# A change to a kernel

A Trainium2 kernel in raw Bass. Each change is traced through the code before it is run; then its result is given, and at the end why.

## The inputs

From the reference program:

~~~python
D_MODEL = 1024
BATCH = 1
SEQ = 256
DEPTH = 2
N_MEM = 256
ATT_GROUPS = ((128, 1), (512, 4), (2048, 16))
N_ATT_GROUPS = len(ATT_GROUPS)
ATT_HEADS = 4
ATT_HEAD_DIM = 128
ATT_WIDTH = ATT_HEADS * ATT_HEAD_DIM
Q_BLOCK = 128
HGRN_EXPAND = 128
HGRN_WIDTH = D_MODEL
HGRN_HEADS = HGRN_WIDTH // HGRN_EXPAND
HGRN_CHUNK = 64
D_FF = 2816
X_HEADS = 4
X_HEAD_DIM = D_MODEL // X_HEADS
ROPE_THETA = 10000.0
EPS = 1e-6
IN_SIZES = (N_ATT_GROUPS * ATT_WIDTH,) * 3 + (HGRN_WIDTH,) * 4 + (D_MODEL,) * 2
N_IN = sum(IN_SIZES)
HEAD_DIM = 64
D_MIX = D_MODEL
N_HEADS_A = 4
N_HEADS_B = 4
N_HEADS_C = D_MIX // HEAD_DIM - N_HEADS_A - N_HEADS_B
ROPE_DIM = HEAD_DIM // 4
ROPE_THETA_2 = 500000.0
MOBA_BLOCK = 256
MOBA_TOPK = 3
DSA_TOPK = 256
IDX_HEADS = 8
IDX_DIM = 64
N_MOD = 9
RMS_EPS = 1e-6
NEG = -1e30
D_IN = sum(SPLIT_SIZES)
_drawn_inputs = setup_inputs
def setup_inputs(seed=0):
    out = dict(first_inputs(seed))
    for name, value in second_inputs(seed + 1).items():
        if name != "x":
            out[name + "_2"] = value
    return out
def setup_inputs(seed=0):
    import zlib
    import numpy as np
    out = dict(_drawn_inputs(seed))
    spreads = {}
    factors = {'ffn1_norm': 3.086,
     'hgrn_head_norm': 4.608,
     'xattn_norm': 8.0,
     'mem_norm': 7.478,
     'ffn2_norm': 3.87,
     'qk_g_2': 8.0,
     'out_g_2': 4.01}
    for name, (base, spread) in spreads.items():
        noise = np.random.default_rng([zlib.crc32(name.encode()), seed]).standard_normal(out[name].shape)
        drawn = base * np.exp(spread * noise) if base else spread * noise
        out[name] = __import__('jax').numpy.asarray(drawn.astype(out[name].dtype))
    for name, factor in factors.items():
        out[name] = (out[name] * factor).astype(out[name].dtype)
    return out
~~~

## The kernel

This version passes the check below. Parts that the changes do not touch are left out, as marked.

~~~python
from contextlib import ExitStack
import numpy as np
import concourse.bass as bass
from concourse import mybir
F32 = mybir.dt.float32
F32R = mybir.dt.float32r
BF16 = mybir.dt.bfloat16
I32 = mybir.dt.int32
U8 = mybir.dt.uint8
ACT = mybir.ActivationFunctionType
ALU = mybir.AluOpType
AX = mybir.AxisListType
# ... lines 13 to 16 left out
DEPTH = 2
D_FF = 2816
CHUNKS = D_FF // T
# ... lines 20 to 33 left out
FFN_A = 0
MIX = FFN_A + FFN_TILES
M_I0, M_F, M_Q, M_I1 = MIX, MIX + 2, MIX + 6, MIX + 10
M_QK, M_V = MIX + 12, MIX + 24
M_OG, M_GA, M_GB = MIX + 30, MIX + 34, MIX + 38
M_YB, M_YA = MIX + 42, MIX + 46
M_KV0 = M_YA + 2
M_OUT = M_KV0 + 2
M_KV1 = M_OUT + 4
X_Q = M_KV1 + 2
X_V = X_Q + 4
X_O = X_V + 4
FFN_B = X_O + 4
TILES_1 = FFN_B + FFN_TILES
# ... lines 48 to 56 left out
FFN_C = 0
Z_QI = FFN_C + FFN_TILES
# ... lines 59 to 61 left out
Z_V = Z_A + 2
Z_C = Z_V + 4
Z_O = Z_C + 4
FFN_D = Z_O + 4
TILES_2 = FFN_D + FFN_TILES
TILES = DEPTH * (TILES_1 + TILES_2)
LATE = (6, 8)
def late_tile(p0, j):
    return p0 + 3 * LATE[j] + 4
KEPT = {late_tile(p0, j): j for j in range(len(LATE)) for l in range(DEPTH)
        for p0 in (l * TILES_1 + FFN_A, l * TILES_1 + FFN_B, DEPTH * TILES_1 + l * TILES_2 + FFN_C,
                   DEPTH * TILES_1 + l * TILES_2 + FFN_D)}
def g_slot(i):
    return 2 + LATE.index(i) if i in LATE else i % 2
def tiles_1(l):
    at = l * TILES_1
    return [at + t for t in (FFN_A, MIX, M_F, M_Q, M_I1, M_QK, M_OG, M_YB, M_YA, M_KV0, M_OUT, M_KV1, X_Q, X_V, X_O,
                             FFN_B)]
def tiles_2(l):
    at = DEPTH * TILES_1 + l * TILES_2
    return [at + t for t in (FFN_C, Z_QI, Z_V, Z_O, FFN_D)]
ONE_TOTAL = dict(
    pool_chain=13, merged_hi=2, mem_hi_ready=1, att_hi_ready=8, gu_done=22, silu_done=44, prod_done=44, t_done=24,
# ... lines 85 to 88 left out
    scores_done=8, scores_read=12, max_ready=8, exp_ready=8, probs_ready=8, pt_done=8, pt_ready=8, pv_done=8,
# ... lines 90 to 94 left out
TWO_TOTAL = dict(
    pool_chain=7, gu_done=22, silu_done=44, prod_done=44, t_done=24, ghi_ready=24, g_ready=24, down_done=6, out_done=2,
    x_ready=12, sq_ready=12, var_ready=6, log_done=6, rstd_ready=6, h_scaled=12, xt_done=12, h_hi_ready=12, h_ready=12,
    evac_done=15, rot_done=7, rot_scaled=7, rope_done=7, o_done=8, o_sq=4, o_var=4, o_rstd=4, o_scaled=4,
    o_turned=4, o_hi_ready=4, o_ready=4, scores_done=8, scores_read=8, max_ready=8, exp_ready=8, pt_done=8, pt_ready=8,
    pv_done=8, ada_done=22, head_sq=4, head_ss=4, head_var=4, head_rs=4,
    head_ready=4, ki_ready=1, logit_done=6, relu_ready=6, relu_used=6, z_done=8, zm_ready=8, soft_ready=8,
    l_ready=8, cum_done=8, arg_ready=8, a_ready=8, wi_ready=2,
# ... lines 103 to 119 left out
C_W = C_SIN + T
# ... lines 121 to 130 left out
def program(nc, x_in, mem_t, pos, c_row, gain_rows, stream, ada, vec, con, lmask, out):
    with ExitStack() as ctx:
# ... lines 133 to 182 left out
        con_sb = sb("con_sb", [P, C_W])
# ... lines 184 to 200 left out
        ps = ctx.enter_context(nc.psum_tensor("ps", [P, 8, 512], F32))
# ... lines 202 to 205 left out
        def C(at, n):
            return con_sb[:, at:at + n]
        ident, ones = C(C_ID, P), C(C_ONE, P)
        loaded = [sem(f"slot_loaded{j}") for j in range(RING)]
        ada_loaded = [sem(f"ada_loaded{j}") for j in range(2)]
        first = sem("tile_done")
        s = {"tile_done": first}
        for name in (
            "gu_done", "t_done", "ghi_ready", "g_ready", "out_done", "var_ready", "xt_done", "row_loaded", "rs_ready", "first_row", "row_sent", "mods_ready", "dve_chain", "act_chain", "pool_chain", "w_hi_ready", "w_lo_ready", "merged_hi", "mem_hi_ready", "att_hi_ready", "silu_done", "prod_done", "x_ready", "sq_ready",
# ... lines 215 to 217 left out
            "scores_read", "max_ready", "exp_ready", "probs_ready", "pt_done", "pt_ready", "pv_done",
# ... lines 219 to 221 left out
            "l_ready", "log_done", "h_scaled", "h_hi_ready", "down_done", "mem_loaded", "c_loaded", "con_loaded", "ones_loaded", "con_next",
# ... lines 223 to 226 left out
        S = type("S", (), s)
        base = {}
        def stage(n):
            base.clear()
            for total in (ONE_TOTAL, ONE_TOTAL, FINAL_TOTAL, TWO_TOTAL)[:n]:
                for name, count in total.items():
                    base[s[name].num] = base.get(s[name].num, 0) + count
        def nth(which, count):
            return base.get(which.num, 0) + count
        def hi_of(p):
            return kept_hi[KEPT[p]][:] if p in KEPT else w_hi[:, p % HIGHS, :]
        def lo_of(p):
            return kept_lo[KEPT[p]][:] if p in KEPT else ring_lo[:, p % RING, :]
        def high(act, p):
            if p >= TILES:
                return
            if p >= HIGHS:
                act.wait_ge(S.tile_done, p - HIGHS + 1)
            act.wait_ge(loaded[p % RING], 16 * (p // RING + 1))
            nc.scalar.activation(hi_of(p), ring[:, p % RING, :], ACT.Copy).then_inc(S.w_hi_ready, 1)
        def low(dve, p):
            if p >= TILES:
                return
            dve.wait_ge(S.w_hi_ready, p + 1)
            nc.vector.tensor_tensor(lo_of(p), ring[:, p % RING, :], hi_of(p).bitcast(F32), ALU.subtract).then_inc(S.w_lo_ready, 1)
        def triple(out, w, x, start, stop, group=False):
            for n, (a, b) in enumerate(((w[0], x[0]), (w[0], x[1]), (w[1], x[0]))):
# ... lines 254 to 259 stand in the diff
            return pair[0][:, k, a:b], pair[1][:, k, a:b]
        def project(pe, p, bank, src, inputs=None, middle=None):
            pe.wait_ge(S.w_lo_ready, p + 1)
            for n in range(2):
                if n == 1 and middle:
                    middle()
                for k in range(KD):
                    if inputs is not None and n == 0 and k % 4 == 0:
                        pe.wait_ge(S.h_ready, nth(S.h_ready, inputs + k // 4 + 3))
                    mm = triple(ps[:, bank, n * T:(n + 1) * T], weights(p, k * T + n * P, k * T + (n + 1) * P),
                                both(src, k), k == 0, k == KD - 1)
            mm.then_inc(S.tile_done, 1)
        def project_tok(pe, p, bank, src):
            pe.wait_ge(S.w_lo_ready, p + 1)
            for t in range(2):
                for k in range(KD):
                    mm = triple(ps[:, bank, t * T:(t + 1) * T], both(src, k, t * P, (t + 1) * P),
                                weights(p, k * T, (k + 1) * T), k == 0, k == KD - 1)
            mm.then_inc(S.tile_done, 1)
        def stream_in(sp, first, end):
            for p in range(first, end):
                if p >= RING:
                    sp.wait_ge(S.tile_done, p - RING + 1)
# ... lines 283 to 296 left out
        def h_high(act, n, q, base):
            b, h = q // 2, q % 2
            act.wait_ge(S.xt_done, nth(S.xt_done, 4 * n + q + 1))
            nc.scalar.activation(h_hi[:, 4 * h:4 * h + 4, b * P:(b + 1) * P],
                                 ps[:, base + q, :].rearrange("p (k t) -> p k t", k=4),
# ... lines 302 to 408 left out
        def flip_x(pe, n, b, base):
            for q in (2 * b, 2 * b + 1):
                pe.wait_ge(S.h_scaled, nth(S.h_scaled, 4 * n + q + 1))
                for j in range(4):
                    at = (4 * (q % 2) + j) * P
                    mm = nc.tensor.transpose(ps[:, base + q, j * P:(j + 1) * P], xs[:, b, at:at + P], ident)
                mm.then_inc(S.xt_done, 1)
# ... lines 416 to 423 left out
        def residual(dve, chain, q, bank, scale):
            part = part_of(x, q)
            nc.vector.scalar_tensor_tensor(out=part, in0=ps[:, bank, :], scalar=scale, in1=part,
# ... lines 427 to 441 left out
        def h_low(dve, n, q, base):
# ... lines 443 to 445 left out
            nc.vector.tensor_tensor(h_lo[at], ps[:, base + q, :].rearrange("p (k t) -> p k t", k=4),
# ... lines 447 to 567 left out
        def gate_pair(dve, chain, q, bank, ready):
            ready(q)
            nc.vector.tensor_tensor(part_of(xs, q), ps[:, bank + q, :], row_of(ROW_GATE, q), ALU.mult)
            ready(q + 1)
            chain(nc.vector.tensor_tensor(part_of(xs, q + 1), ps[:, bank + q + 1, :], row_of(ROW_GATE, q + 1),
# ... lines 573 to 575 left out
        def shift_dve(dve, chain, n, p, row_count, bank=None, ready=None, f=None):
            rows_ready(dve, row_count)
            if bank is not None:
# ... lines 579 to 581 left out
            if bank is not None:
                gate_pair(dve, chain, 0, bank, ready)
# ... lines 584 to 591 left out
            if bank is not None:
                gate_pair(dve, chain, 2, bank, ready)
# ... lines 594 to 596 left out
            if bank is not None:
# ... lines 598 to 608 left out
        def shift_z_dve(dve, chain, n, p, row_count, bank, ready, f):
# ... lines 610 to 612 left out
            gate_pair(dve, chain, 0, bank, ready)
# ... lines 614 to 620 left out
            gate_pair(dve, chain, 2, bank, ready)
# ... lines 622 to 636 left out
        def first_pair(pe, p, n, base, banks, done=None):
            pe.wait_ge(S.w_lo_ready, p + 1)
            for b in range(2):
                for k in range(KD):
                    if k % 4 == 0:
                        pe.wait_ge(S.h_ready, nth(S.h_ready, 4 * n + 2 * b + k // 4 + 1))
                    if b == 0 and k == 4:
                        pe.wait_ge(S.w_lo_ready, p + 2)
                    if b == 0 and k == 6:
                        flip_x(pe, n, 1, base)
                    mm = triple(ps[:, banks[b], :], both(h2, k, b * P, (b + 1) * P),
                                weights(p + k // 4, (k % 4) * 512, (k % 4 + 1) * 512), k == 0, k == KD - 1)
                    if b == 1 and k % 4 == 3:
                        mm.then_inc(S.tile_done, 1)
                if b == 0 and done is not None:
                    mm.then_inc(done, 1)
        def half_pair(pe, p, half, banks, src, b, ks=range(4)):
            for k in ks:
                mm = triple(ps[:, banks[b], :], both(src, 4 * half + k, b * P, (b + 1) * P),
                            weights(p, k * 512, (k + 1) * 512), half == 0 and k == 0, half == 1 and k == 3)
            return mm
        def project_half(pe, p, half, banks, src, free):
            pe.wait_ge(S.w_lo_ready, p + 1)
            for b in range(2):
                if half == 0:
# ... lines 662 to 672 stand in the diff
                                weights(p + k // 4, (k % 4) * 512, (k % 4 + 1) * 512), k == 0, k == KD - 1)
                    if b == 1 and k % 4 == 3:
                        mm.then_inc(S.tile_done, 1)
                if b == 0:
                    mm.then_inc(done, 1)
                    if not turn_last:
                        flip_x(pe, n, 1, base)
# ... lines 680 to 685 stand in the diff
            def part(col, half, b):
                pe.wait_ge(S.w_lo_ready, p + 2 * col + half + 1)
                return half_pair(pe, p + 2 * col + half, half, (base + col, base + 2 + col), src, b)
            for half in range(2):
                for j in range(2):
                    if ready is S.att_ready or j == 0:
                        pe.wait_ge(ready, nth(ready, first + (2 * half + j if ready is S.att_ready else half) + 1))
                mm = part(0, half, 0)
                if half == 0:
                    part(0, 0, 1).then_inc(S.tile_done, 1)
            mm.then_inc(S.out_done, 1)
            part(1, 0, 0)
            part(1, 1, 0).then_inc(S.out_done, 1)
            part(0, 1, 1).then_inc(S.tile_done, 1)
            part(1, 0, 1).then_inc(S.tile_done, 1)
            between()
            part(1, 1, 1).then_inc(S.tile_done, 1)
        def out_ready(dve, p, n):
            def wait(q):
                if q < 2:
                    dve.wait_ge(S.out_done, nth(S.out_done, 2 * n + q + 1))
                elif q == 2:
                    dve.wait_ge(S.tile_done, p + 2)
# ... lines 709 to 715 stand in the diff
                                weights(p, k * 512, (k + 1) * 512), half == 0 and k == 0, half == 1 and k == 3)
                return mm
            def flip(i, blocks):
                for b in blocks:
                    pe.wait_ge(S.prod_done, nth(S.prod_done, 2 * (CHUNKS * f + i) + b + 1))
                    for a in range(2):
                        bank = 2 * (i % 2) + (b if i == CHUNKS - 1 else 0)
                        mm = nc.tensor.transpose(ps[:, bank, a * T + b * P:a * T + (b + 1) * P],
                                                 g_f[:, i % 2, b, a * P:(a + 1) * P], ident)
                mm.then_inc(S.t_done, 1)
            def down(i, b, p, hs=(0, 1)):
                for h in hs:
                    for a in range(2):
                        c = a * T + b * P
                        mm = triple(ps[:, 4 + 2 * b + h, :], both((g_hi, g_lo), g_slot(i), c, c + P),
                                    weights(p, a * D + h * 512, a * D + (h + 1) * 512), i == 0 and a == 0,
                                    i == CHUNKS - 1 and a == 1)
# ... lines 733 to 739 stand in the diff
                p = p0 + 3 * i - 1
                if i > 1:
                    pe.wait_ge(S.w_lo_ready, p + 1)
                    for b in range(2):
                        mm = gate_up(i, 0, p, b)
                    mm.then_inc(S.tile_done, 1)
                flip(i - 1, (0, 1))
                pe.wait_ge(S.w_lo_ready, p + 2)
                gate_up(i, 1, p + 1, 0).then_inc(S.gu_done, 1)
                gate_up(i, 1, p + 1, 1).then_inc(S.tile_done, 1)
                pe.wait_ge(S.g_ready, nth(S.g_ready, (CHUNKS + 1) * f + i))
                pe.wait_ge(S.w_lo_ready, p + 3)
                if i == 1 and f == 0 and between:
                    pe.wait_ge(S.mem_var, 1)
                mm = down(i - 1, 0, p + 2)
                if i - 1 not in LATE:
                    mm = down(i - 1, 1, p + 2)
                mm.then_inc(S.tile_done, 1)
            last, p = CHUNKS - 1, p0 + FFN_TILES - 4
            pe.wait_ge(S.w_lo_ready, p + 1)
            for b in range(2):
                mm = gate_up(last, 0, p, b)
# ... lines 762 to 764 left out
            gate_up(last, 1, p + 1, 0).then_inc(S.gu_done, 1)
# ... lines 766 to 771 left out
            down(LATE[0], 1, late_tile(p0, 0))
# ... lines 773 to 775 left out
            down(LATE[1], 1, late_tile(p0, 1))
# ... lines 777 to 779 left out
            if near:
                near()
            down(last, 1, p + 3, (1,)).then_inc(S.tile_done, 1)
            if after:
                after()
        def c_load(pool):
            pool.dma_start(silu_c, c_row.broadcast_to([P, D])).then_inc(S.c_loaded, 16)
        def ada_pool(pool, l, first, done, free, f, row=False, then=None):
            for i in range(PER_FFN):
# ... lines 789 to 794 left out
                else:
                    if i == 4 and then:
                        then()
                    pool.wait_ge(S.ada_done, nth(S.ada_done, done + i - 1))
                pool.dma_start(e_buf[(i + 1) % 2][:].rearrange("p k t -> p (k t)"),
                               ada[l * 2 * PER_FFN + first + i]).then_inc(ada_loaded[(i + done) % 2], 16)
        def ada_product(dve, l, layers, done, i):
            w = e_buf[(i + 1) % 2][:].rearrange("p k t -> p (k t)")
            at = 2 * PER_FFN + 2 * ((2 * layers + 2 * l) * PER_FFN + done + i)
            dve.wait_ge(ada_loaded[(i + done) % 2], l * (16 * PER_FFN) + 16 * (layers * PER_FFN + (done + i) // 2 + 1))
            if i == 0:
                dve.wait_ge(S.silu_row, 1 + l + (layers + done > 0) + (layers > 0) * (1 + (done > 0)))
# ... lines 807 to 820 left out
        def ffn_act(act, p0, f, late, between=None, row=None):
            def silu(i, b):
                if late is not None and i == 0:
                    act.wait_ge(S.rs_ready, 2 * late + b + 1)
                if b == 0:
                    act.wait_ge(S.gu_done, nth(S.gu_done, CHUNKS * f + i + 1))
                else:
                    act.wait_ge(S.tile_done, p0 + (2 if i == 0 else 3 * i + 1))
                nc.scalar.activation(g_f[:, i % 2, b, :], ps[:, 2 * (i % 2) + b, 0:T], ACT.Silu,
                                     scale=1.0 if late is None else rs[:, b:b + 1]).then_inc(S.silu_done, 1)
            def tile_high(t):
                act.wait_ge(S.tile_done, p0 + t + 1)
                high(act, p0 + t + HIGHS)
# ... lines 834 to 836 left out
            if between:
# ... lines 838 to 842 left out
            for i in range(1, CHUNKS):
                if i >= 2:
                    tile_high(3 * i - 2)
                if i == 3 and between:
                    between()
# ... lines 848 to 863 left out
        def ffn_dve(dve, l, layers, p0, f, late, products=True, between=None):
# ... lines 865 to 875 left out
            low(dve, p0 + HIGHS)
# ... lines 877 to 879 left out
            low(dve, p0 + 1 + HIGHS)
            for i in range(1, CHUNKS):
                if i >= 2:
                    low(dve, p0 + 3 * i - 2 + HIGHS)
# ... lines 884 to 886 left out
                if i < CHUNKS - 1:
                    low(dve, p0 + 3 * i - 1 + HIGHS)
                    gated(i, 0)
                    gated(i, 1)
                    low(dve, p0 + 3 * i + HIGHS)
# ... lines 892 to 895 left out
                    if between:
                        between(i)
            last = CHUNKS - 1
            gated(last, 0)
            low(dve, p0 + 3 * last - 1 + HIGHS)
# ... lines 901 to 922 left out
        def first_sp(sp):
            sp.dma_start(con_sb[:, 0:C_BD], con[:, 0:C_BD]).then_inc(S.ones_loaded, 16)
# ... lines 925 to 938 left out
            sp.dma_start(con_sb[:, C_BD:C_W], con[:, C_BD:C_W]).then_inc(S.con_loaded, 16)
# ... lines 940 to 1009 left out
        b_flat = hb[:].rearrange("p k t -> p (k t)")
        hq_flat = hq[:].rearrange("p k t -> p (k t)")
        hi_flat = hi[:].rearrange("p a v -> p (a v)")
        def halves(buf, half):
            v = buf[:].rearrange("p k (g two c) -> p (k g) two c", two=2, c=half)
            return v[:, :, 0, :], v[:, :, 1, :]
        def flipped_block(j):
            return ps[:, 2 + j // 4, (j % 4) * P:(j % 4 + 1) * P] if j < 8 else ps[:, 7, T:T + P]
        def upper(part, half):
            return part.rearrange("p (g two c) -> p g two c", two=2, c=half)[:, :, 1, :]
        def one_pe(pe, l):
            FFN_A, MIX, M_F, M_Q, M_I1, M_QK, M_OG, M_YB, M_YA, M_KV0, M_OUT, M_KV1, X_Q, X_V, X_O, FFN_B = tiles_1(l)
            if l == 0:
                pe.wait_ge(S.ones_loaded, 16)
                flip_x(pe, 0, 0, 4)
            ffn_pe(pe, FFN_A, 0, 0, False, (lambda: mem_pe(pe)) if l == 0 else None, lambda: flip_x(pe, 1, 0, 4))
            if l == 0:
                pe.wait_ge(S.con_loaded, 16)
            first_pair(pe, MIX, 1, 4, (0, 1))
            for n in range(2, 10):
                if n >= 3:
                    pe.wait_ge(S.evac_done, nth(S.evac_done, n - 2))
                project(pe, MIX + n, n % 3, h2)
# ... lines 1033 to 1038 stand in the diff
                for g in range(2):
                    if i >= 1:
                        pe.wait_ge(S.level_used, nth(S.level_used, 2 * (i - 1) + g + 1))
                    for hd in range(4 * g, 4 * g + 4):
                        j = hd % 4
                        if i == 0:
                            mm = nc.tensor.matmul(ps[:, 4 + 2 * g, j * P:(j + 1) * P], sta[:, hd, 0:P],
                                                  mov[:, hd, P:T], start=True, stop=True)
                            continue
                        for t in range(2):
                            at = (j % 2) * T + t * P
                            right, n = mov[:, hd, t * P:(t + 1) * P], P
                            if i < LEVELS:
                                right, n = upper(right, levels[i]), P // 2
                            mm = nc.tensor.matmul(ps[:, 4 + 2 * g + j // 2, at:at + n],
                                                  sta[:, hd, t * P:(t + 1) * P], right, start=True, stop=True)
                    mm.then_inc(S.level_done, 1)
            for i in range(LEVELS + 1):
                for n in (2 * i, 2 * i + 1):
                    pe.wait_ge(S.evac_done, nth(S.evac_done, 12 + n - 2))
                    (project if n < 12 else project_tok)(pe, M_QK + n, (12 + n) % 3, h2)
                if i == LEVELS:
                    pe.wait_ge(S.cumsum_ready, nth(S.cumsum_ready, 4))
# ... lines 1062 to 1067 left out
            for hd in range(HG):
# ... lines 1069 to 1072 left out
                nc.tensor.matmul(o, hi[:, 0, v], a_hg[:, hd, 0:2, :].rearrange("p a t -> p (a t)"),
                                 start=True, stop=False, skip_group_check=True)
                mm = nc.tensor.matmul(o[:, P:T], hi[:, 1, v], a_hg[:, hd, 2, :], start=False, stop=True,
                                      skip_group_check=True)
# ... lines 1077 to 1099 left out
            def flip(hd):
# ... lines 1101 to 1104 left out
                for g in range(NG):
                    for c, at in enumerate((g * P, 3 * P + g * T, 3 * P + g * T + P)):
                        if hd >= 1 and 3 * g + c == 8:
                            pe.wait_ge(S.att_ready, nth(S.att_ready, hd))
                        mm = nc.tensor.transpose(flipped_block(3 * g + c), p[:, at:at + P], ident)
                mm.then_inc(S.pt_done, 1)
            def weigh(hd):
# ... lines 1112 to 1115 left out
                for g in range(NG):
                    v = slice((g * HEADS + hd) * DH, (g * HEADS + hd + 1) * DH)
                    nc.tensor.matmul(o, val[:, 0, v], prob_t[:, g, 0:T], start=(g == 0), stop=False,
                                     skip_group_check=True)
                    mm = nc.tensor.matmul(o[:, P:T], val[:, 1, v], prob_t[:, g, T:T + P], start=False,
                                          stop=(g == NG - 1), skip_group_check=True)
# ... lines 1122 to 1158 left out
            flip_x(pe, 2, 0, 0)
            pe.wait_ge(S.yb_used, nth(S.yb_used, 4))
            project(pe, M_KV1 + 1, 7, (mem_hi, mem_lo), middle=lambda: flip_x(pe, 2, 1, 0))
# ... lines 1162 to 1171 left out
            def x_flip(hd):
# ... lines 1173 to 1175 left out
                for kt in range(2):
                    for t in range(2):
                        mm = nc.tensor.transpose(ps[:, 6 + hd % 2, kt * T + t * P:kt * T + (t + 1) * P],
                                                 prob[hd % 2][:, t * T + kt * P:t * T + (kt + 1) * P], ident)
# ... lines 1180 to 1189 left out
                        c = hd * XHD + dt * P
                        mm = nc.tensor.matmul(ps[:, hd, dt * T:(dt + 1) * T], val[:, kt, c:c + P],
                                              pt[:, (hd % 2) * 512 + kt * T:(hd % 2) * 512 + (kt + 1) * T],
                                              start=(kt == 0), stop=(kt == 1))
                mm.then_inc(S.pv_done, 1)
            project(pe, X_Q, 0, h2, inputs=8)
            project(pe, X_Q + 1, 1, h2)
            x_scores(0)
            project(pe, X_Q + 2, 2, h2)
            x_scores(1)
            x_flip(0)
            project(pe, X_Q + 3, 3, h2)
            x_scores(2)
            x_flip(1)
            x_value(0)
            x_scores(3)
            x_flip(2)
            x_value(1)
            x_weigh(0)
            x_flip(3)
            x_value(2)
            x_weigh(1)
            x_value(3)
# ... lines 1213 to 1219 stand in the diff
                first_act(act)
                act.wait_ge(S.vec_ready, 1)
                mem_act(act)
            ffn_act(act, FFN_A, 0, 2 * l, (lambda: tables_act(act)) if l == 0 else None, 1 if l == 0 else None)
            ln_table()
            last_high(act, 0, 1)
            act.wait_ge(S.ada_done, nth(S.ada_done, PER_FFN - 1))
            mix_act(act, 1, FFN_A + FFN_TILES - 2)
            def evac(p, out, bank, func=ACT.Copy, scale=1.0, then=None):
                act.wait_ge(S.tile_done, p + 1)
                src = ps[:, bank, :]
                if len(out.shape) == 3:
                    src = src.rearrange("p (a t) -> p a t", a=2)
                nc.scalar.activation(out, src, func, scale=scale).then_inc(S.evac_done, 1)
                if then:
                    then()
                high(act, p + HIGHS)
            def evac_pair(p, out, banks):
                act.wait_ge(S.tile_done, p + 2)
                for b in range(2):
                    nc.scalar.activation(out[:, b, :], ps[:, banks[b], :], ACT.Copy).then_inc(S.evac_done, 1)
                high(act, p + 1 + HIGHS)
# ... lines 1242 to 1302 left out
            def exps(hd):
# ... lines 1304 to 1307 left out
                nc.scalar.activation(p[:, 3 * P:], p[:, 3 * P:], ACT.Exp, bias=small[:, 1:2],
                                     accum_out=small[:, 3:4]).then_inc(S.exp_ready, 1)
# ... lines 1310 to 1355 left out
            def x_exps(hd):
# ... lines 1357 to 1362 left out
                ins.then_inc(S.exp_ready, 1)
# ... lines 1364 to 1397 left out
            ffn_act(act, FFN_B, 1, 2 * l + 1, row=2 + l)
            last_high(act, 1, 1)
            act.wait_ge(S.ada_done, nth(S.ada_done, 2 * PER_FFN - 1))
            if l < DEPTH - 1:
                late_act(act, 4, FFN_B + FFN_TILES - 2)
        def with_ready(dve, chain, ready, base, scale):
            def into(q):
                ready(q)
                residual(dve, chain, q, base + q, scale)
# ... lines 1407 to 1409 left out
        def one_dve(dve, l, chain):
            FFN_A, MIX, M_F, M_Q, M_I1, M_QK, M_OG, M_YB, M_YA, M_KV0, M_OUT, M_KV1, X_Q, X_V, X_O, FFN_B = tiles_1(l)
# ... lines 1412 to 1423 left out
            ffn_dve(dve, l, 0, FFN_A, 0, True, between=once if l == 0 else None)
# ... lines 1425 to 1564 left out
            def soften(hd, parts, count, mask, scale, at):
                p = prob[hd % 2]
                dve.wait_ge(S.scores_done, nth(S.scores_done, count + 1))
# ... lines 1568 to 1586 left out
            def normalise(hd, count, at, cuts):
                p = prob[hd % 2]
                dve.wait_ge(S.exp_ready, nth(S.exp_ready, count + 1))
# ... lines 1590 to 1683 left out
            ffn_dve(dve, l, 0, FFN_B, 1, True, between=ahead)
            into = with_ready(dve, chain, ffn_ready(dve, FFN_B, 1), 4, 0.5)
            if l < DEPTH - 1:
                late_dve(dve, chain, 4, FFN_B + FFN_TILES - 2, 4 * l + 4, into, 1)
# ... lines 1688 to 1732 left out
        def final_act(act):
# ... lines 1734 to 1742 left out
            def root(r, v, count):
                act.wait_ge(S.var_ready, nth(S.var_ready, count))
                nc.scalar.activation(r, v, ACT.Ln, scale=1.0 / D).then_inc(S.log_done, 1)
                act.wait_ge(S.log_done, nth(S.log_done, count))
# ... lines 1747 to 1766 left out
        def final_dve(dve, chain, into, row_count):
# ... lines 1768 to 1771 left out
            def root(r, v, t, count):
                dve.wait_ge(S.rstd_ready, nth(S.rstd_ready, count))
# ... lines 1774 to 1821 left out
            var(1)
            gain_of(2)
            chain(gain_of(3))
            low(dve, FINAL_P + 1 + HIGHS)
            root(rs[:, 1:2], vs[:, 1:2], rt[:, 1:2], 3)
            plain_var(1)
            both_roots(1)
            moved(2)
            moved(3)
            for q in range(4):
                normed(q)
            h_low(dve, 0, 2, 4)
            h_low(dve, 0, 3, 4)
        fq = qk
        ropes = ((0, 2), (2, 2), (4, 1), (5, 2), (7, 2), (9, 2), (11, 2))
        N_ROPE = len(ropes)
        NORMED = 3
        w_idx = small2
        score = hb[:].rearrange("p k t -> p (k t)")[:, 0:3 * P]
        dsa_mask = hb[:].rearrange("p k t -> p (k t)")[:, 3 * P:6 * P]
        m8 = hb[:].rearrange("p k t -> p (k t)")[:, 6 * P:6 * P + 16]
        relu = e_buf[0][:].rearrange("p k t -> p (k t)").rearrange("p (u n) -> p u n", u=4)
        st = a_hg[:].rearrange("p a b c -> p (a b c)").rearrange("p (u n) -> p u n", u=8)
# ... lines 1845 to 1850 stand in the diff
        by_head = "p (g d) -> p g d"
        units = [(0, (0, 2, 4, 6)), (0, (1, 3, 5, 7))] + [(1, hs) for hs in ((0, 2), (1, 3), (4, 6), (5, 7))]
        HEADS_2 = HA + HB
        def stick_head(n):
            return n + 1 - 2 * (n % 2)
        def unit_cols(qt, i):
            n = P * (qt + 1)
            return slice(i * n, (i + 1) * n)
        def tile_bank(n):
            return n % 3 if n < 13 else (3, 7)[n - 13]
# ... lines 1861 to 1869 stand in the diff
                    pe.wait_ge(S.evac_done, nth(S.evac_done, min(n, 13) - 2))
                if n == 5:
                    pe.wait_ge(S.wi_ready, nth(S.wi_ready, 2))
                if n == 2:
                    pe.wait_ge(S.w_lo_ready, p + 1)
                    for k in range(KD):
                        mm = triple(ps[:, 2, 0:T], weights(p, k * T, k * T + P), both(h2, k), k == 0, k == KD - 1)
                    mm.then_inc(S.tile_done, 1)
                elif 7 <= n < 11:
                    project_tok(pe, p, n % 3, h2)
                else:
                    project(pe, p, tile_bank(n), h2, inputs=4 if n == 0 else None)
            def head_sums(j):
                pe.wait_ge(S.head_sq, nth(S.head_sq, j - NORMED + 1))
                if j > NORMED:
                    pe.wait_ge(S.head_var, nth(S.head_var, j - NORMED))
                nc.tensor.matmul(ps[:, 3, :], C(C_BD, P),
                                 e_buf[1][:, 2 * (j - NORMED):2 * (j - NORMED) + 2, :].rearrange("p k t -> p (k t)"),
                                 start=True, stop=True).then_inc(S.head_ss, 1)
            def rotate(j):
                at, n = ropes[j]
                if j >= NORMED:
                    pe.wait_ge(S.head_ready, nth(S.head_ready, j - NORMED + 1))
# ... lines 1893 to 1897 left out
                nc.tensor.matmul(ps[0:r, 4, 0:n * T], con_sb[0:r, C_R2:C_R2 + r],
# ... lines 1899 to 1907 left out
            for t in range(2):
                mm = nc.tensor.transpose(ps[:, 2, T + t * P:T + (t + 1) * P], fq[:, 4, t * P:(t + 1) * P], ident)
# ... lines 1910 to 1932 left out
                                              fq[r, 4, 0:P * (qt + 1)], start=True, stop=True)
                        if i == len(even) - 1:
                            mm.then_inc(S.logit_done, 1)
            for n in range(9, 14):
                tile(n)
            def scores_sticks(n):
                if n < 2:
                    pe.wait_ge(S.relu_ready, nth(S.relu_ready, len(units)))
                    pe.wait_ge(S.rope_done, nth(S.rope_done, N_ROPE))
                else:
                    pe.wait_ge(S.scores_read, nth(S.scores_read, n - 1))
                pe.wait_ge(S.evac_done, nth(S.evac_done, 13 if n < 4 else 15))
                if n >= 2:
                    pe.wait_ge(S.zm_ready, nth(S.zm_ready, n - 1))
                qa, ka = (9, 11) if n < HA else (5, 7)
                r, i = slice(HD * (n % 2), HD * (n % 2 + 1)), (n % HA) // 2
                q, k = fq[r, qa + i, :], fq[r, ka + i, :]
                c = stick_head(n)
                rc = slice(HD * (c % 2), HD * (c % 2 + 1))
                qc, kc = fq[rc, 13 + c // 2, :], fq[rc, 17 + c // 2, :]
                nc.tensor.matmul(ps[:, 4 + n % 2, 0:P], q[:, 0:P], k[:, 0:P], start=True, stop=True)
                nc.tensor.matmul(ps[:, n % 2, T:3 * P], kc[:, P:T], qc[:, P:T], start=True, stop=True)
                nc.tensor.matmul(ps[:, 4 + n % 2, P:3 * P], q[:, P:T], k, start=True,
# ... lines 1956 to 1971 stand in the diff
                nc.tensor.matmul(ps[:, 2, P:T], ones, ll[:, T:3 * P], start=False, stop=True,
                                 skip_group_check=True)
                nc.tensor.matmul(ps[:, 2, T:3 * P], C(C_TRI, P), ll[:, T:3 * P], start=True, stop=True,
                                 skip_group_check=True).then_inc(S.cum_done, 1)
            def weigh(n, kind, head, w, ready, done):
                j = n // 2
                pe.wait_ge(ready, nth(ready, n + 1))
                if j < 2:
                    pe.wait_ge(S.evac_done, nth(S.evac_done, 15 - j))
                elif j == 2:
                    pe.wait_ge(S.o_ready, nth(S.o_ready, 1))
                elif j == 3:
                    pe.wait_ge(S.scores_read, nth(S.scores_read, HEADS_2 - 1))
                v = (kind * HEADS_2 + head) * HD
                at = kind * P + (head % 2) * HD
                to = ps[:, OUT_BANK[j], :]
                nc.tensor.matmul(to[:, at:at + HD], w[:, 0:P], val[:, 0, v:v + HD], start=True, stop=True,
                                 skip_group_check=True)
                nc.tensor.matmul(to[:, T + at:T + at + HD], w[:, P:T], val[:, 0, v:v + HD], start=True, stop=False,
                                 skip_group_check=True)
                nc.tensor.matmul(to[:, T + at:T + at + HD], w[:, T:3 * P], val[:, 1, v:v + HD], start=False, stop=True,
                                 skip_group_check=True).then_inc(done, 1)
            def turn_back(j):
                pe.wait_ge(S.o_scaled, nth(S.o_scaled, j + 1))
                for kind in range(2):
                    for t in range(2):
                        at = t * T + kind * P
                        mm = nc.tensor.transpose(ps[:, OUT_BANK[j], kind * T + t * P:kind * T + (t + 1) * P],
                                                 o_tok[:, j, at:at + P], ident)
# ... lines 2001 to 2028 left out
                if 0 <= i - 1 < HEADS_2:
                    sums(i - 1)
                if 0 <= n < HEADS_2:
                    weigh(n, 0, n, pt2[:, n % 2, :], S.pt_ready, S.pv_done)
                    weigh(n, 1, stick_head(n), st[:, 6 + n % 2, :], S.a_ready, S.o_done)
                if i >= 5 and i % 2 == 1:
                    turn_back((i - 5) // 2)
                if i == 2:
                    scores_sticks(4)
            pe.wait_ge(S.arg_ready, nth(S.arg_ready, HEADS_2))
            for c in range(2):
                for pair in range(2):
                    mm = out_part(c, 0, 1, pair)
                mm.then_inc(S.tile_done, 1)
            turn_back(3)
            pe.wait_ge(S.o_ready, nth(S.o_ready, 3))
            for c in range(2):
                pe.wait_ge(S.w_lo_ready, Z_O + 2 + c + 1)
                out_part(c, 1, 0, 0)
            pe.wait_ge(S.o_ready, nth(S.o_ready, 4))
            for c in range(2):
                out_part(c, 1, 0, 1).then_inc(S.out_done, 1)
            for c in range(2):
# ... lines 2052 to 2058 stand in the diff
            ln_table()
            last_high(act, 0, 1)
            act.wait_ge(S.ada_done, nth(S.ada_done, PER_FFN - 1))
            shift_z_act(act, 1, FFN_C + FFN_TILES - 2)
            def evac(n):
                p = Z_QI + n
                act.wait_ge(S.tile_done, p + 1)
                src = ps[:, tile_bank(n), :].rearrange("p (a t) -> p a t", a=2)
                if n == 2:
                    nc.scalar.activation(fq[:, 4, :], ps[:, 2, 0:T], ACT.Copy).then_inc(S.evac_done, 1)
                elif n < 2:
                    nc.scalar.activation(fq[:, 2 * n:2 * n + 2, :], src, ACT.Copy).then_inc(S.evac_done, 1)
                elif n < 7:
                    at = 5 + 2 * (n - 3)
                    nc.scalar.activation(e_buf[1][:, 2 * (n - 3):2 * (n - 3) + 2, :], src,
                                         ACT.Square).then_inc(S.head_sq, 1)
                    nc.scalar.activation(fq[:, at:at + 2, :], src, ACT.Copy).then_inc(S.evac_done, 1)
                elif n < 11:
                    nc.scalar.activation(val[:, :, (n - 7) * T:(n - 6) * T], src, ACT.Copy).then_inc(S.evac_done, 1)
                else:
                    at = (13, 17, 15, 19)[n - 11]
                    nc.scalar.activation(fq[:, at:at + 2, :], src, ACT.Copy).then_inc(S.evac_done, 1)
                high(act, p + HIGHS)
# ... lines 2082 to 2113 left out
            def exps(n):
# ... lines 2115 to 2119 left out
                nc.scalar.activation(p[:, P:3 * P], p[:, P:3 * P], ACT.Exp, bias=small[:, at + 1:at + 2],
                                     accum_out=to[:, 4 + n % 2:5 + n % 2]).then_inc(S.exp_ready, 1)
            def softplus(c):
                act.wait_ge(S.zm_ready, nth(S.zm_ready, c + 1))
                if c >= 2:
                    act.wait_ge(S.l_ready, nth(S.l_ready, c - 1))
# ... lines 2126 to 2175 left out
            ffn_act(act, FFN_D, 1, None, row=2 + DEPTH if l < DEPTH - 1 else None)
# ... lines 2177 to 2179 left out
            if l < DEPTH - 1:
                act.wait_ge(S.ada_done, nth(S.ada_done, 2 * PER_FFN - 1))
                shift_act(act, 3, FFN_D + FFN_TILES - 2)
# ... lines 2183 to 2197 left out
        def two_dve(dve, l, chain):
            FFN_C, Z_QI, Z_V, Z_O, FFN_D = tiles_2(l)
# ... lines 2200 to 2206 left out
            ffn_dve(dve, l, DEPTH, FFN_C, 0, False)
            shift_z_dve(dve, chain, 1, FFN_C + FFN_TILES - 2, row_count + 3, 4, ffn_ready(dve, FFN_C, 0), 0)
# ... lines 2209 to 2227 left out
            def turn(j):
# ... lines 2229 to 2233 left out
                nc.vector.tensor_tensor(rope_b[0:r, 0:n, :], ps[0:r, 4, 0:n * T].rearrange("p (a t) -> p a t", a=n),
                                        con_sb[0:r, C_SIN:C_SIN + T].unsqueeze(1).broadcast_to([r, n, T]),
# ... lines 2236 to 2306 left out
            def stick_log(n):
# ... lines 2308 to 2310 left out
                nc.vector.scalar_tensor_tensor(out=st[:, 4 + n % 2, :], in0=z_masked[n % 3], scalar=0.0,
                                               in1=st[:, 2 + n % 2, :], op0=ALU.max,
                                               op1=ALU.add).then_inc(S.l_ready, 1)
# ... lines 2314 to 2375 left out
            ffn_dve(dve, l, DEPTH, FFN_D, 1, False, products=l < DEPTH - 1, between=ahead)
            ready = ffn_ready(dve, FFN_D, 1)
            if l < DEPTH - 1:
                shift_dve(dve, chain, 3, FFN_D + FFN_TILES - 2, row_count + 9, 4, ready, 1)
# ... lines 2380 to 2389 left out
        def two_pool(pool, l):
# ... lines 2391 to 2411 left out
            for j, (at, n) in enumerate(ropes):
# ... lines 2413 to 2420 left out
                nc.gpsimd.tensor_tensor(rope_a[0:r, 0:n, :], part,
                                        con_sb[0:r, C_COS:C_COS + T].unsqueeze(1).broadcast_to([r, n, T]),
# ... lines 2423 to 2441 left out
        with nc.Block() as block:
            @block.sync
            def _(sp):
# ... lines 2445 to 2448 left out
                sp.dma_start(con_sb[:, C_OWN:C_W], con[:, C_OWN + C_NEXT:C_W + C_NEXT]).then_inc(S.con_next, 16)
# ... lines 2450 to 2457 left out
            def _(pe):
# ... lines 2459 to 2466 left out
            def _(act):
# ... lines 2468 to 2477 left out
            def _(dve):
# ... lines 2479 to 2486 left out
            def _(pool):
# ... lines 2488 to 2494 left out
def constants():
# ... lines 2496 to 2504 left out
    for base in (0, HD):
        for d in range(r):
            c[base + d + r, C_R2 + base + d] = -1
            c[base + d, C_R2 + base + d + r] = 1
# ... lines 2509 to 2526 left out
    for base in (0, r, HD, HD + r):
        c[base:base + r, n_cos:n_cos + T] = np.cos(ang)
        c[base:base + r, n_sin:n_sin + T] = np.sin(ang)
# ... lines 2530 to 2552 left out
    both = np.concatenate([gate.reshape(D, CHUNKS, 1, T), up.reshape(D, CHUNKS, 1, T)], axis=2)
# ... lines 2554 to 2646 left out
~~~

## The check

Each version is built for the chip and then run in the instruction-level simulator with its race detector on. The run must end, and the outputs must be finite and agree with the reference within bounds. A version can fail by a data race, a semaphore race, a deadlock, NaN or inf, wrong values, a read of memory that it has not written, or a refusal by the build. The simulator fills memory that was never written with NaN and refuses most reads of bytes that still belong to an earlier tile. The race detector takes semaphore waits and drains, with what follows from them, as order. Queue order serves between TensorE's matmuls and transposes, except in the row-tile case below; on another engine it does not order a compute instruction's write after an earlier compute instruction's read, whatever the distance. It also counts as data races, when nothing orders them, two engines on one PSUM bank and 32-partition quadrant, reads included; two matmuls from different row tiles of one tiling mode into one bank and quadrant; and two Pool instructions in which different Q7 cores both read or both write the same 16 partitions, the cores being counted from each operand's start partition. A wait on an engine's compute instruction covers its earlier compute instructions. Most reads of SBUF or PSUM bytes last written under another tensor's name are refused, padding included.

## Change 1, to the kernel above

~~~diff
--- before.py
+++ after.py
@@ -254,6 +254,10 @@
                 mm = nc.tensor.matmul(out, a, b, start=start and n == 0, stop=stop and n == 2,
                                       skip_group_check=group)
             return mm
+        def hold_clock(bank, count):
+            for _ in range(count):
+                nc.tensor.matmul(ps[:, bank, :], ident, con_sb[:, 0:512], start=True, stop=True,
+                                 skip_group_check=True)
         def weights(p, a, b):
             return hi_of(p)[:, a:b], lo_of(p)[:, a:b]
         def both(pair, k, a=0, b=T):
@@ -662,11 +666,13 @@
                     pe.wait_ge(S.evac_done, nth(S.evac_done, free + b))
                 mm = half_pair(pe, p, half, banks, src, b)
             mm.then_inc(S.tile_done, 1)
-        def first_three(pe, p, n, base, banks, done, turn_last):
+        def first_three(pe, p, n, base, banks, done, turn_last, hold):
             for b in range(2):
                 for k in range(KD):
                     if b == 0 and k % 4 == 0:
                         pe.wait_ge(S.w_lo_ready, p + k // 4 + 1)
+                    if k == 0:
+                        hold_clock(banks[b], hold[2 * b])
                     if k % 4 == 0:
                         pe.wait_ge(S.h_ready, nth(S.h_ready, 4 * n + 2 * b + k // 4 + 1))
                     mm = triple(ps[:, banks[b], :], both(h2, k, b * P, (b + 1) * P),
@@ -680,6 +686,7 @@
                     pe.wait_ge(S.w_lo_ready, p + 3)
                 mm = half_pair(pe, p + 2, 0, (banks[0] + 2, banks[1] + 2), h2, b)
                 if b == 0 and turn_last:
+                    hold_clock(banks[1], hold[1])
                     flip_x(pe, n, 1, base)
             mm.then_inc(S.tile_done, 1)
         def out_pairs(pe, p, base, src, ready, first, between):
@@ -709,7 +716,7 @@
                 else:
                     dve.wait_ge(S.tile_done, p + 4)
             return wait
-        def ffn_pe(pe, p0, f, n, shift, between=None, near=None, after=None):
+        def ffn_pe(pe, p0, f, n, shift, between=None, near=None, after=None, hold=(0, 0, 0)):
             def gate_up(i, half, p, b):
                 for k in range(4):
                     mm = triple(ps[:, 2 * (i % 2) + b, :], both(h2, 4 * half + k, b * P, (b + 1) * P),
@@ -733,7 +740,7 @@
                     if i == CHUNKS - 1 and 2 * b + h < 3:
                         mm.then_inc(S.down_done, 1)
                 return mm
-            first_three(pe, p0, n, 4, (0, 1), S.gu_done, shift)
+            first_three(pe, p0, n, 4, (0, 1), S.gu_done, shift, hold)
             if between:
                 between()
             for i in range(1, CHUNKS - 1):
@@ -1033,6 +1040,8 @@
             for half in range(2):
                 project_half(pe, M_I1 + half, half, (10 % 3, 11 % 3), h2, 8)
             def level(i):
+                if i in (2, 3):
+                    hold_clock(3, 2)
                 if i < LEVELS:
                     pe.wait_ge(S.e_ready, nth(S.e_ready, i + 1))
                 sta, mov = (e_buf[i % 2], e_buf[i % 2]) if i < LEVELS else (hk, hq)
@@ -1213,7 +1222,7 @@
             x_weigh(2)
             x_weigh(3)
             out_pairs(pe, X_O, 4, (o_hi, o_lo), S.att_ready, HEADS, lambda: flip_x(pe, 3, 0, 4))
-            ffn_pe(pe, FFN_B, 1, 3, False, near=(lambda: flip_x(pe, 4, 0, 4)) if l < DEPTH - 1 else None)
+            ffn_pe(pe, FFN_B, 1, 3, False, near=(lambda: flip_x(pe, 4, 0, 4)) if l < DEPTH - 1 else None, hold=(2, 0, 0))
         def one_act(act, l, chain):
             FFN_A, MIX, M_F, M_Q, M_I1, M_QK, M_OG, M_YB, M_YA, M_KV0, M_OUT, M_KV1, X_Q, X_V, X_O, FFN_B = tiles_1(l)
             if l == 0:
@@ -1845,6 +1854,7 @@
         z_masked = [st[:, 0, :], st[:, 1, :], hb[:].rearrange("p k t -> p (k t)")[:, 7 * P:10 * P]]
         pt2 = prob_t
         OUT_BANK = (7, 3, 7, 4)
+        HOLD_FLIP, HOLD_SUMS = {6: 1, 7: 2}, {}
         o_tok = hk[:].rearrange("p k t -> p (k t)").rearrange("p (j n) -> p j n", j=4)
         stat = e_buf[1][:].rearrange("p k t -> p (k t)")
         exp_sum, o_ms, o_eps, o_rs = (stat[:, i * 32:(i + 1) * 32].rearrange("p (j g) -> p j g", j=4) for i in range(4))
@@ -1861,9 +1871,15 @@
         def two_pe(pe, l):
             FFN_C, Z_QI, Z_V, Z_O, FFN_D = tiles_2(l)
             if l == 0:
+                hold_clock(3, 7)
                 flip_x(pe, 0, 0, 4)
-            ffn_pe(pe, FFN_C, 0, 0, True, after=lambda: flip_x(pe, 1, 0, 4))
+            def z_flip():
+                hold_clock(3, 8)
+                flip_x(pe, 1, 0, 4)
+            ffn_pe(pe, FFN_C, 0, 0, True, after=z_flip, hold=(3, 0 if l == 0 else 1, 2))
+            hold_clock(3, 2)
             flip_x(pe, 1, 1, 4)
+            hold_clock(3, 2)
             def tile(n):
                 p = Z_QI + n
                 if n >= 3:
@@ -1956,16 +1972,18 @@
                                  stop=True).then_inc(S.scores_done, 1)
                 nc.tensor.matmul(ps[:, n % 2, 0:T], kc[:, 0:P], qc, start=True, stop=True).then_inc(S.z_done, 1)
             def flip(n):
-                pe.wait_ge(S.exp_ready, nth(S.exp_ready, n + 1))
                 if n >= 1:
                     pe.wait_ge(S.pt_ready, nth(S.pt_ready, n))
+                hold_clock(6, HOLD_FLIP.get(n, 0))
+                pe.wait_ge(S.exp_ready, nth(S.exp_ready, n + 1))
                 for c, at in enumerate((0, P, 2 * P)):
                     mm = nc.tensor.transpose(ps[:, 6, c * P:(c + 1) * P], prob_2[n % 3][:, at:at + P], ident)
                 mm.then_inc(S.pt_done, 1)
             def sums(c):
-                pe.wait_ge(S.l_ready, nth(S.l_ready, c + 1))
                 if c >= 1:
                     pe.wait_ge(S.arg_ready, nth(S.arg_ready, c))
+                hold_clock(2, HOLD_SUMS.get(c, 0))
+                pe.wait_ge(S.l_ready, nth(S.l_ready, c + 1))
                 ll = st[:, 4 + c % 2, :]
                 nc.tensor.matmul(ps[:, 2, 0:T], C(C_TRI, P), ll[:, 0:T], start=True, stop=False,
                                  skip_group_check=True)
@@ -2052,7 +2070,8 @@
                 out_part(c, 1, 1, 0)
                 out_part(c, 1, 1, 1).then_inc(S.tile_done, 1)
             flip_x(pe, 2, 0, 4)
-            ffn_pe(pe, FFN_D, 1, 2, True, after=(lambda: flip_x(pe, 3, 0, 4)) if l < DEPTH - 1 else None)
+            ffn_pe(pe, FFN_D, 1, 2, True, after=(lambda: flip_x(pe, 3, 0, 4)) if l < DEPTH - 1 else None,
+                   hold=(3, 1, 2))
         def two_act(act, l, chain):
             FFN_C, Z_QI, Z_V, Z_O, FFN_D = tiles_2(l)
             ffn_act(act, FFN_C, 0, None)
~~~

### Trace

1. The hunks in order.
   - `hold_clock(bank, count)`: `count` matmuls, stationary `ident`, moving `con_sb[:, 0:512]`, into the whole of `ps[:, bank, :]`; no increment.
   - `first_three`: holds on `banks[b]` at k = 0, and on `banks[1]` before the late `flip_x`.
   - `ffn_pe`: new argument `hold=(0, 0, 0)`, passed on.
   - `level`: two holds in bank 3 at i = 2 and 3.
   - FFN_B call: `hold=(2, 0, 0)`.
   - `HOLD_FLIP = {6: 1, 7: 2}`, `HOLD_SUMS = {}`.
   - `two_pe`: bank 3 holds of 7, 8, 2 and 2; FFN_C gets `(3, 0 or 1, 2)`.
   - Two-part `flip` and `sums`: waits swapped, hold between, banks 6 and 2.
   - FFN_D: `hold=(3, 1, 2)`.

2. Operands. Stationary is 128 columns, moving is 512 columns, output is 512 fp32, 2048 bytes, one bank. The Trainium skill's PSUM page allows one bank per matmul, and its TensorE page allows 512 moving columns. Both operands are SBUF. `skip_group_check=True` and `start=True, stop=True` match the names `matmul` already takes. The form is legal.

3. What a hold leaves. It writes a whole bank and sets its bits. The PSUM page says `first_mm` clears the bits of the bank and quadrants, so a hold inside an open accumulation group would damage it, and a later `start=True` overwrites whatever a hold left. Each site therefore needs: no open group, no unread result, no other engine reading the bank.

4. Does every read of `con_sb[:, 0:512]` see loaded bytes? Two loads fill it: `0:C_BD` (`ones_loaded`) and `C_BD:C_W` (`con_loaded`). FFN_A, which at l = 0 starts before `pe.wait_ge(S.con_loaded, 16)`, gets the default zeros, so `range(0)` issues nothing. The first hold is in `level(2)`, after that wait on the same queue. Whether 512 exceeds `C_BD` does not matter.

5. Does the reload race? `sp.dma_start(con_sb[:, C_OWN:C_W], ...)` rewrites the tail, and holds in layer 1's FFN_B or at the start of `two_pe` could overlap it if `C_OWN < 512`. The layout lines and SP's waits are left out. The swapped section ends with the cosine and sine tables, and `ident`, `ones`, `C_TRI`, `C_BD` and `C_R2` are separate constants; five 128-column blocks would be 640. No printed line places `C_OWN` below 512, so no fault is shown, though a doubt stays.

6. `first_three` at FFN_B, hold 2 in bank 0 before the `h_ready` wait. Bank 0 last held head 0's value product from `ps[:, hd, dt * T:...]`. `out_pairs` waits `S.att_ready` for each of 2 * half + j = 0..3, thus all four heads, and what it multiplies, `o_hi` and `o_lo`, comes from those banks. Its own results sit in base 4. The hold follows on the same queue, so bank 0 is drained.

7. `first_three` at FFN_C. Earlier FFN: `last` = 10, so its transposes go to bank 2 * 0 + b, banks 0 and 1. Are they read before the holds? The closing `down(last, ...)` multiplies `g_hi` and `g_lo` made from those banks, and the regular loop shows the form, `pe.wait_ge(S.g_ready, ...)` before `down`; the last waits are left out. Their consumption is required by the data those matmuls read. The down sums are in banks 4 to 7. Banks 0 and 1 are free; the hold of 3 in bank 0 and of 2 in bank 1 precede `start=True` at k = 0.

8. Middle hold, `hold_clock(banks[1], hold[1])`. It comes after b = 0 finished in bank 0 and its half pair left an open group in bank 2. Bank 1 is not open until b = 1. ACT's `silu(i=0, b=0)` after `gu_done` reads bank 0, not bank 1. The increments `mm.then_inc(done, 1)` and the trailing `tile_done` still hang on their own matmuls, because `hold_clock` does not rebind `mm`. At l = 0 of FFN_C this hold is 0.

9. FFN_D, holds in banks 0 and 1 before `h_ready`. Which banks hold the output projection? The first halves accumulate across `turn_back(3)` in bank 4, and the b = 1 part waits `arg_ready` at `HEADS_2`, which frees bank 2; that suggests base 0, where DVE's `gate_pair` reads banks 0 and 1. Could a hold meet that read? `flip_x(pe, 2, 0, 4)` precedes it and waits `h_scaled` for q = 0 and 1; those rows are made after `gate_pair(dve, chain, 0, bank, ready)` covers q = 0 and 1. Both banks are read by then, closing the middle hold in bank 1 too.

10. Bank 3 in `two_pe`. Its last FFN use is i = 9: 2 * 1 + 1 = 3, written by `gate_up`. Its readers are silu and the product, and `flip(9, (0, 1))` waits `prod_done` for both blocks; odd chunks transpose into bank 2 only. That drains bank 3 before the `after` hook, so `z_flip`'s 8, the two 2s and the opening 7 (after layer 1's FFN_B) find it idle. After `z_flip`'s 8 and the two 2s the next use is `head_sums`, `start=True`, later on the same queue. Final-stage PE lines between are left out.

11. `level(2)` and `level(3)` in bank 3. Levels write banks 4 to 7 (`4 + 2 * g + j // 2`); projections use `(12 + n) % 3`, banks 0 to 2; `project_half` uses 1 and 2. FFN_A's use of bank 3 ended before. Lines 1062 to 1067 are left out and could touch bank 3; none of the printed lines does.

12. `flip(n)` in bank 6. At n = 6, `pt_ready` reaches 6: the copy out of flip 5 is done before one hold; at n = 7, `pt_ready` 7 before two. Then `exp_ready` n + 1, then three transposes into columns 0 to 383. The hold also covers 384 to 511: does anyone keep data there? Scores use 0, 1, 4, 5; sums 2; weighted sums 7, 3, 4. No printed user of bank 6's tail.

13. Can the swapped waits deadlock? `pt_ready` n depends on flip n - 1, already issued, and `exp_ready` is still awaited before the transposes read `prob_2`. Both are monotone thresholds on one queue, so the order cannot change which are met. `sums` keeps `l_ready` and `arg_ready`; `HOLD_SUMS.get(c, 0)` is always 0, so it issues nothing.

14. Weighing. No semaphore count changes, no wait is lost, and every hold is overwritten by a fresh group. The riskiest new access is FFN_D's hold in bank 0 ahead of `h_ready`, closed by `pe.wait_ge(S.h_scaled, ...)` in the preceding `flip_x`. What remains is the unseen `C_OWN` and hidden users of bank 3 around `level`. The forecast is a pass.

Verdict before the run: it passes the check (chance of passing: 82 in 100).

### Result

The version passed the check.

## Why change 1 passed

A near version failed with a data race:

~~~text
PsumBankConflict: PSUM bank conflict (core 0): PE WRITE(ps) and the earlier DVE READ(ps) both use PSUM bank 3, partitions 0-31, and nothing orders them: the earlier instruction is DVE instruction #1569 and engine PE is only synchronized with DVE instructions through #1567.
Prior Instruction I-24096 : DVE TensorTensor wait:S[tile_done]>=320 out=[dt.float32@e1_set+1536:[[2048, 128], [1, 512]]] in=[dt.float32@ps_set+1536:[[4096, 128], [1, 512]], dt.float32@rows_69_set+2560:[[3072, 128], [1, 512]]] op=AluOpType.mult  update:S[dve_chain]++1
[cut]
~~~

From that version to this one:

~~~diff
--- before.py
+++ after.py
@@ -673,5 +673,5 @@
                         pe.wait_ge(S.w_lo_ready, p + k // 4 + 1)
                     if k == 0:
-                        hold_clock(banks[1] + 2, hold[2 * b])
+                        hold_clock(banks[b], hold[2 * b])
                     if k % 4 == 0:
                         pe.wait_ge(S.h_ready, nth(S.h_ready, 4 * n + 2 * b + k // 4 + 1))
@@ -687,5 +687,5 @@
                 mm = half_pair(pe, p + 2, 0, (banks[0] + 2, banks[1] + 2), h2, b)
                 if b == 0 and turn_last:
-                    hold_clock(banks[1] + 2, hold[1])
+                    hold_clock(banks[1], hold[1])
                     flip_x(pe, n, 1, base)
             mm.then_inc(S.tile_done, 1)
~~~

The easiest place to break is FFN_D's `first_three`, where holds run before the `h_ready` wait and before the late `flip_x`. DVE's `gate_pair` may still be reading the output projection, one bank per q (`bank + q`).

In the near version the target was `banks[1] + 2`, bank 3. The message shows DVE #1569, a `mult` with input `ps_set+1536` (bank 3, q = 3) waiting `tile_done` >= 320. The tile counts put Z_O of layer 0 at 316, so 320 is `Z_O + 4`. PE was ordered only through #1567. The message does not name the hold; the first, three matmuls, is likely.

Here the holds go to `banks[b]` and `banks[1]`, banks 0 and 1. Their reads belong to `gate_pair(dve, chain, 0, bank, ready)`, which feeds the rows that the preceding `flip_x(pe, 2, 0, 4)` awaits: `pe.wait_ge(S.h_scaled, nth(S.h_scaled, 4 * n + q + 1))` for q = 0 and 1. The reads of banks 2 and 3 belong to q = 2 and 3, which that `flip_x` does not await.

The deciding rule is the check's: two engines on one bank and quadrant need an order. The Trainium skill's PSUM page agrees, calling such an overlap a collision error on trn2. The near version was not run on a chip.

The trace in hindsight. The forecast was right. Step 9 decided it: `h_scaled` for q = 0 and 1 covers the DVE reads of banks 0 and 1, and the near run shows bank 3 lacks that cover at the same point. Steps 5, 7, 10 and 11 rest partly on left-out lines: where `C_OWN` lies, the waits that end an FFN, `flip(9, (0, 1))` after the printed loop (which stops at `flip(8, ...)`), and lines around `level`. Step 9's base 0 was inferred; the message's bank 3 for q = 3 confirms it. The pass settles the doubts about `C_OWN` and bank 3 in the check only.

To carry over. When a filler matmul that writes a PSUM bank is added ahead of its neighbour's wait, list the last reader of that exact bank and find an earlier wait on the same queue that covers it; a wait covering banks 0 and 1 need not cover bank 3.
